# A change to a kernel

A Trainium2 kernel in Tile. Each change is traced through the code before it is run; then its result is given, and at the end why.

## The reference

~~~python
import jax, jax.numpy as jnp
from jax import lax
import numpy as np
D_MODEL = 1024
BATCH = 1
SEQ = 2048
DEPTH = 1
CONV_WIDTH = 3
CONV_DIM = D_MODEL
CONV_GROUPS = 8
SGU_DIM = D_MODEL
SGU_HEADS = 8
SGU_HEAD_DIM = SGU_DIM // SGU_HEADS
CHUNK = 128
N_BRANCHES = 2
D_FF = 4 * D_MODEL
IN_COLS = 3 * CONV_DIM + 2 * SGU_DIM + N_BRANCHES * D_MODEL
EPS = 1e-6
kernel_name = "hybrid_shortconv_chunked_sgu_block"
SPLIT_POINTS = [
    CONV_DIM,
    2 * CONV_DIM,
    3 * CONV_DIM,
    3 * CONV_DIM + SGU_DIM,
    3 * CONV_DIM + 2 * SGU_DIM,
    3 * CONV_DIM + 2 * SGU_DIM + D_MODEL,
]
def rms_norm(x, g):
    xf = x.astype(jnp.float32)
    y = xf * lax.rsqrt(jnp.mean(xf * xf, axis=-1, keepdims=True) + EPS)
    return (y * g.astype(jnp.float32)).astype(x.dtype)
def layer_norm(x, g, b):
    xf = x.astype(jnp.float32)
    mu = jnp.mean(xf, axis=-1, keepdims=True)
    xc = xf - mu
    var = jnp.mean(xc * xc, axis=-1, keepdims=True)
    y = xc * lax.rsqrt(var + EPS) * g.astype(jnp.float32) + b.astype(jnp.float32)
    return y.astype(x.dtype)
def causal_depthwise_conv(z, w):
    seq = z.shape[1]
    zp = jnp.pad(z, ((0, 0), (CONV_WIDTH - 1, 0), (0, 0)))
    y = w[0] * zp[:, 0:seq]
    for k in range(1, CONV_WIDTH):
        y = y + w[k] * zp[:, k:k + seq]
    return y
def chunked_spatial_gating(u, v, w_s, b_s, ln_g, ln_b):
    bsz, seq, _ = v.shape
    n_chunks = seq // CHUNK
    vn = layer_norm(v, ln_g, ln_b).reshape(bsz, n_chunks, CHUNK, SGU_HEADS, SGU_HEAD_DIM)
    causal_mask = jnp.tril(jnp.ones((CHUNK, CHUNK), dtype=w_s.dtype))
    mixed = jnp.einsum('hts,bnshd->bnthd', w_s * causal_mask, vn)
    mixed = mixed + jnp.transpose(b_s)[None, None, :, :, None]
    return u * mixed.reshape(bsz, seq, SGU_DIM)
def setup_inputs(seed: int = 0) -> dict:
    key = jax.random.key(seed)
    ks = jax.random.split(key, 14)
    f32 = jnp.float32
    x = jax.random.normal(ks[0], (BATCH, SEQ, D_MODEL), f32)
    norm_mix = 1.0 + 0.02 * jax.random.normal(ks[1], (DEPTH, D_MODEL), f32)
    w_in = jax.random.normal(ks[2], (DEPTH, D_MODEL, IN_COLS), f32) * D_MODEL ** -0.5
    conv_w = jax.random.normal(ks[3], (DEPTH, CONV_WIDTH, CONV_DIM), f32) * CONV_WIDTH ** -0.5
    sgu_w = jax.random.normal(ks[4], (DEPTH, SGU_HEADS, CHUNK, CHUNK), f32) * CHUNK ** -0.5
    sgu_b = 1.0 + 0.02 * jax.random.normal(ks[5], (DEPTH, SGU_HEADS, CHUNK), f32)
    sgu_ln_g = 1.0 + 0.02 * jax.random.normal(ks[6], (DEPTH, SGU_DIM), f32)
    sgu_ln_b = 0.02 * jax.random.normal(ks[7], (DEPTH, SGU_DIM), f32)
    w_out = jax.random.normal(ks[8], (DEPTH, D_MODEL, D_MODEL), f32) * D_MODEL ** -0.5
    norm_mlp = 1.0 + 0.02 * jax.random.normal(ks[9], (DEPTH, D_MODEL), f32)
    w_ff1 = jax.random.normal(ks[10], (DEPTH, D_MODEL, D_FF), f32) * D_MODEL ** -0.5
    w_ff2 = jax.random.normal(ks[11], (DEPTH, D_FF, D_MODEL), f32) * D_FF ** -0.5
    final_norm = 1.0 + 0.02 * jax.random.normal(ks[12], (D_MODEL,), f32)
    return {
        "x": x, "norm_mix": norm_mix, "w_in": w_in, "conv_w": conv_w,
        "sgu_w": sgu_w, "sgu_b": sgu_b, "sgu_ln_g": sgu_ln_g, "sgu_ln_b": sgu_ln_b,
        "w_out": w_out, "norm_mlp": norm_mlp, "w_ff1": w_ff1, "w_ff2": w_ff2,
        "final_norm": final_norm,
    }
def reference(x, norm_mix, w_in, conv_w, sgu_w, sgu_b, sgu_ln_g, sgu_ln_b,
              w_out, norm_mlp, w_ff1, w_ff2, final_norm):
    for l in range(DEPTH):
        h = rms_norm(x, norm_mix[l])
        proj = jnp.einsum('bsd,dc->bsc', h, w_in[l])
        c_gate, b_gate, a_in, u, v, g_a, g_b = jnp.split(proj, SPLIT_POINTS, axis=-1)
        y_a = b_gate * causal_depthwise_conv(c_gate * a_in, conv_w[l])
        y_b = chunked_spatial_gating(jax.nn.gelu(u), jax.nn.gelu(v), sgu_w[l], sgu_b[l],
                                     sgu_ln_g[l], sgu_ln_b[l])
        merged = jax.nn.sigmoid(g_a) * y_a + jax.nn.sigmoid(g_b) * y_b
        x = x + jnp.einsum('bsd,de->bse', merged, w_out[l])
        h = rms_norm(x, norm_mlp[l])
        hid = jnp.square(jax.nn.relu(jnp.einsum('bsd,df->bsf', h, w_ff1[l])))
        x = x + jnp.einsum('bsf,fd->bsd', hid, w_ff2[l])
    return rms_norm(x, final_norm)
_first_inputs = setup_inputs
def setup_inputs(seed=0):
    import zlib
    import numpy as np
    out = dict(_first_inputs(seed))
    spreads = {}
    factors = {'norm_mix': 2.697,
     'sgu_b': 35.988,
     'sgu_ln_g': 52.123,
     'sgu_ln_b': 54.375,
     'norm_mlp': 12.8,
     'final_norm': 8.237}
    for name, (base, spread) in spreads.items():
        noise = np.random.default_rng([zlib.crc32(name.encode()), seed]).standard_normal(out[name].shape)
        drawn = base * np.exp(spread * noise) if base else spread * noise
        out[name] = __import__('jax').numpy.asarray(drawn.astype(out[name].dtype))
    for name, factor in factors.items():
        out[name] = (out[name] * factor).astype(out[name].dtype)
    return out
_narrow_inputs = setup_inputs
def setup_inputs(seed=0):
    out = dict(_narrow_inputs(seed))
    wider = {'sgu_b': 3.86, 'sgu_ln_g': 4.08, 'sgu_ln_b': 4.08, 'final_norm': 3.21}
    for name, times in wider.items():
        mean = out[name].mean()
        out[name] = (mean + times * (out[name] - mean)).astype(out[name].dtype)
    return out
_drawn_inputs = setup_inputs
def setup_inputs(seed=0):
    import zlib
    import numpy as np
    out = dict(_drawn_inputs(seed))
    spreads = {}
    factors = {}
    for name, (base, spread) in spreads.items():
        noise = np.random.default_rng([zlib.crc32(name.encode()), seed]).standard_normal(out[name].shape)
        drawn = base * np.exp(spread * noise) if base else spread * noise
        out[name] = __import__('jax').numpy.asarray(drawn.astype(out[name].dtype))
    for name, factor in factors.items():
        out[name] = (out[name] * factor).astype(out[name].dtype)
    return out
~~~

## The kernel

This version passes the check below. Parts that the changes do not touch are left out, as marked.

~~~python
from contextlib import ExitStack
import concourse.bass as bass
import concourse.tile as tile
from concourse import mybir
from concourse.masks import make_identity
from concourse._compat import with_exitstack
F32 = mybir.dt.float32
F32R = mybir.dt.float32r
BF16 = mybir.dt.bfloat16
AF = mybir.ActivationFunctionType
ALU = mybir.AluOpType
P = 128
D = 1024
KT = D // P
EPS = 1e-6
HB = 512
BLK = 2 * HB
CH = HB // P
WARM = 20
NF = 32
NPAIR = NF // 2
ORDER = "1674253"
GROUP = {"1": "b", "6": "b", "7": "b", "4": "b", "2": "d", "5": "c", "3": "c"}
QUARTER = {"2": (0, 0), "3": (0, 1), "4": (1, 0), "5": (1, 1)}
C_SEG, B_SEG, A_SEG, U_SEG, V_SEG, GA_SEG, GB_SEG = range(7)
G_MIX, G_MLP, G_CONV, G_LN = 0, 1, 2, 5
@with_exitstack
def hybrid_block_kernel(
    ctx: ExitStack,
    tc: tile.TileContext,
    x: bass.AP,
# ... lines 32 to 37 left out
    sgu_ln_b: bass.AP,
    w_out: bass.AP,
    norm_mlp: bass.AP,
    w_ff1: bass.AP,
# ... lines 42 to 44 left out
):
    nc = tc.nc
    x, out = x[0], out[0]
    w_in, w_out, w_ff1, w_ff2 = w_in[0], w_out[0], w_ff1[0], w_ff2[0]
    S = x.shape[0]
    NBLK = S // BLK
    H = sgu_w.shape[1]
    lo, hi = slice(0, HB), slice(HB, D)
    def pool(name, bufs, **kw):
        return ctx.enter_context(tc.tile_pool(name=name, bufs=bufs, reuse_waits="tile", **kw))
    const = pool("const", 1)
    stat = pool("stat", 12)
    psum = ctx.enter_context(tc.tile_pool(name="psum", bufs=8, space=bass.MemoryType.PSUM))
# ... lines 58 to 62 left out
    count = [0]
    def nm(s):
        count[0] += 1
        return f"{s}_{count[0]}"
    def slot(dt=F32):
        return big.tile([P, D], dt, tag="big", name=nm("big"))
    def hf(dt=F32):
        return half.tile([P, HB], dt, tag="hf", name=nm("hf"))
    def rq():
        return rawq.tile([P, HB], F32, tag="rq", name=nm("rq"))
    def wtile():
        return wunit.tile([P, 2, HB], F32R, tag="wu", name=nm("wu"))
    def bank():
        return psum.tile([P, HB], F32, tag="ps", name=nm("ps"))
    def small(n):
        return stat.tile([P, n], F32, tag=f"st{n}", name=nm("st"))
    def held(place, dt=F32R):
        shape = [P, 2, CH, HB] if dt == F32R else [P, CH, D]
        return hold.tile(shape, dt, tag=f"hold{place}", name=nm("hold"))
    def add(o, a, b):
        nc.vector.tensor_tensor(o, a, b, ALU.add)
    def sub(o, a, b):
        nc.vector.tensor_tensor(o, a, b, ALU.subtract)
    def mul(o, a, b):
        nc.vector.tensor_tensor(o, a, b, ALU.mult)
    def copy(o, a):
        nc.scalar.activation(o, a, AF.Copy)
    def split(h, l, src):
        copy(h, src)
        sub(l, src, h.bitcast(F32))
    def split_new(src):
        u = wtile()
        split(u[:, 0, :], u[:, 1, :], src)
        return u
    def passes(ps, stat_of, mov_of, first, last, goes_on=False):
        for n, (a, b) in enumerate(((0, 0), (0, 1), (1, 0))):
            nc.tensor.matmul(
                ps,
                lhsT=stat_of(a),
                rhs=mov_of(b),
                start=first and n == 0,
                stop=last and n == 2,
                skip_group_check=goes_on,
            )
    ident = const.tile([P, P], F32, name="ident")
    make_identity(nc, ident)
    mhalf = const.tile([P, 1], F32, name="mhalf")
    nc.gpsimd.memset(mhalf, -0.5)
    junk = const.tile([P, D], BF16, name="junk")
    vecs = const.tile([P, 6 * KT], F32, name="vecs")
    zt = const.tile([P, 2, 2 + BLK], F32, name="zt")
    tails = const.tile([P, KT, 2], F32, name="tails")
    def dram(name, shape):
        return tc.dram_tile(shape, F32, name=name)
    blocks = range(NBLK)
    x1d = [[dram(f"x1d{b}_{i}", [P, D]) for i in range(2 * CH)] for b in blocks]
    h1d = [{p: dram(f"h1d{b}_{p}", [P, CH, HB]) for p in ORDER + "x"} for b in blocks]
    h2d = [{p: dram(f"h2d{b}_{p}", [P, CH, HB]) for p in ORDER} for b in blocks]
    mixd = [[dram(f"mixd{b}_{h}", [P, BLK]) for h in range(H)] for b in blocks]
    md = [{p: dram(f"md{b}_{p}", [P, CH, HB]) for p in ORDER} for b in blocks]
    hidd = [{p: dram(f"hidd{b}_{p}", [P, NPAIR, HB]) for p in ORDER} for b in blocks]
    sgd = [dram(f"sgd{i}", [P, D]) for i in range(3)]
    def vec(row, k):
        return vecs[:, row * KT + k : row * KT + k + 1]
    def load_vecs():
        rows = const.tile([6 * KT, P], F32, name="vec_rows")
# ... lines 129 to 136 left out
        ps = bank()
        nc.tensor.transpose(ps[:, : 6 * KT], rows, ident[: 6 * KT, : 6 * KT])
        nc.vector.tensor_copy(vecs, ps[:, : 6 * KT])
    def rstd_of(ssq):
        v = small(1)
        nc.vector.tensor_scalar(v, ssq, 1.0 / D, EPS, ALU.mult, ALU.add)
        r = small(1)
        nc.gpsimd.tensor_tensor(r, v, mhalf, ALU.pow)
        return r
    def rms_row(t):
        ssq = small(1)
        nc.scalar.activation(junk, t, AF.Square, accum_out=ssq)
        nc.vector.tensor_scalar(t, t, rstd_of(ssq), None, ALU.mult)
    def quarter_jobs(row_of, g_row, dst, first_too=False):
        st = {}
        def begin(i):
            t = slot()
            nc.sync.dma_start(out=t, in_=row_of(i))
            rms_row(t)
            st[i] = t
        def turned(i):
            t, a = st.pop(i), slot()
            for k0 in (0, CH):
                ps = bank()
                for k in range(CH):
                    nc.tensor.transpose(
                        ps[:, k * P : (k + 1) * P], t[:, (k0 + k) * P : (k0 + k + 1) * P], ident
                    )
                g = vecs[:, g_row * KT + k0 : g_row * KT + k0 + CH]
                nc.vector.tensor_tensor(
                    a[:, k0 * P : (k0 + CH) * P].rearrange("p (k t) -> p k t", k=CH),
                    ps.rearrange("p (k t) -> p k t", k=CH),
                    g.unsqueeze(2).to_broadcast([P, CH, P]),
                    ALU.mult,
                )
            st["a", i] = a
        def sums(r):
            a1, a2 = st.pop(("a", r)), st.pop(("a", r + CH))
            a11, a12, a21, a22 = a1[:, lo], a1[:, hi], a2[:, lo], a2[:, hi]
            def sink(p, a):
                nc.gpsimd.dma_start(out=dst[p][:, r, :], in_=a)
            sink("1", a11)
            s1, s2, s3, s4 = hf(), hf(), hf(), hf()
            add(s1, a21, a22)
            sub(s2, s1, a11)
            sink("6", s2)
            sub(s3, a11, a21)
            sink("7", s3)
            sink("4", a22)
            sink("2", a12)
            sink("5", s1)
            sub(s4, a12, s2)
            sink("3", s4)
            if first_too:
                sink("x", a21)
        out = []
        for r in range(CH):
            for i in (r, r + CH):
                out += [lambda i=i: begin(i), lambda i=i: turned(i)]
            out.append(lambda r=r: sums(r))
        return out
    def quarters(hq, src, p, place=None):
        parts = []
        def load():
            for r in range(CH):
                t = rq()
                nc.sync.dma_start(out=t, in_=src[p][:, r, :])
                parts.append(t)
        def prep():
            t = held(place or p)
            for r, part in enumerate(parts):
                tr = slice(r * P, (r + 1) * P)
                split(t[:, 0, :, tr], t[:, 1, :, tr], part.rearrange("p (k t) -> p k t", k=CH))
            hq[p] = t
        return load, prep
    def step(load, prep, run):
        return {"load": load, "prep": prep, "run": run, "before": []}
    def nothing():
        pass
    def bring(s, load, prep):
        f, g = s["load"], s["prep"]
        s["load"] = lambda: (load(), f())
        s["prep"] = lambda: (prep(), g())
    def drive(steps, loads_ahead, prep_ahead):
        nl, npre = 0, 0
        for s, st in enumerate(steps):
            while nl < min(len(steps), s + loads_ahead + 1):
                steps[nl]["load"]()
                nl += 1
            while npre < min(len(steps), s + prep_ahead + 1):
                steps[npre]["prep"]()
                npre += 1
            for f in st["before"]:
                f()
            st["run"]()
    def weight_sums(p, raw, st, keep):
        b11, b12, b21, b22 = raw
        if p == "6":
            sub(b11, b12, b11)
            sub(b12, b22, b12)
        if p == "6" or (p == "4" and not keep):
            t = hf()
            sub(t, b22, b11)
            st["t2"] = t
        if p == "4":
            sub(st["t2"], b21, st["t2"])
        return {
            "1": b11, "6": st.get("t2"), "7": b12, "4": st.get("t2"),
            "2": b21, "5": b11, "3": b22,
        }[p]
    def pair_steps(hq, cols, sink):
        raw, units, st = [], {}, {}
        def load():
            for n in range(2):
                for k in range(2):
                    t = rq()
                    src = cols[n][k * HB : (k + 1) * HB, :]
                    nc.sync.dma_start(
                        out=t.rearrange("p (k c) -> p k c", k=CH),
                        in_=src.rearrange("(k p) c -> p k c", p=P),
                    )
                    raw.append(t)
        def prep(p):
            b11, b21, b12, b22 = raw
            units[p] = split_new(weight_sums(p, (b11, b12, b21, b22), st, True))
        def run(p):
            first = p in "125"
            if first:
                st[GROUP[p]] = bank()
            ps = st[GROUP[p]]
            u, h = units.pop(p), hq[p]
            for k in range(CH):
                passes(
                    ps,
                    lambda a: u[:, a, k * P : (k + 1) * P],
                    lambda b: h[:, b, k, :],
                    first and k == 0,
                    k == CH - 1,
                    not first,
                )
            if p in "167":
                st["s" + p] = hf()
                copy(st["s" + p], ps)
            else:
                m, n = QUARTER[p]
                sink(m, n, ps, {"2": st["s1"], "3": st["s6"], "5": st["s7"], "4": None}[p])
        return {
            p: step(load if p == "1" else nothing, lambda p=p: prep(p), lambda p=p: run(p))
            for p in ORDER
        }
    def stagger(pairs):
        place = {}
        for i, pr in enumerate(pairs):
            for n, p in enumerate(ORDER):
                place[7 * i + 2 * n + 1] = pr[p]
        return [place[k] for k in sorted(place)]
    def plus(t, ps, addend):
        if addend is None:
            return ps
        add(t, ps, addend)
        return t
# ... lines 298 to 316 left out
    def turn_sgu():
        w3 = sg.pop("w3")
        sg["w"] = []
        for q in range(H // 4):
# ... lines 321 to 329 left out
            sg["w"].append(t)
    def sgu_product(h, parts):
        ps = bank()
        for c in range(2):
            o = ps[:, c * 2 * P : (c + 1) * 2 * P]
            r = sg["w"][(h + c) // 4][:, (h + c) % 4 * 2 * P : ((h + c) % 4 + 1) * 2 * P]
            for n, part in enumerate(parts):
                nc.tensor.matmul(o, lhsT=part(h + c), rhs=r, start=n == 0, stop=n == 1)
        return ps.rearrange("p (c a t) -> p c a t", c=2, a=2)
# ... lines 339 to 344 left out
        parts = [lambda g, v=v: v[:, g * P : (g + 1) * P] for v in (bh, bl)]
# ... lines 346 to 352 left out
    def reload_sgu():
        sg["w"] = []
        for q in range(2):
            t = slot(F32R)
            nc.sync.dma_start(out=t.bitcast(F32), in_=sgd[q])
            sg["w"].append(t)
        sg["bias"] = slot()
        nc.sync.dma_start(out=sg["bias"], in_=sgd[2])
    def ln_jobs(blk, m, gv, sums):
        st = {}
        def norm(i):
            t = gv[i]
            mu, nmu, ssq = small(1), small(1), small(1)
            add(mu, sums[:, 2 * i : 2 * i + 1], sums[:, 2 * i + 1 : 2 * i + 2])
            nc.vector.tensor_scalar(nmu, mu, -1.0 / D, None, ALU.mult)
            nc.vector.tensor_scalar(t, t, nmu, None, ALU.add)
            nc.scalar.activation(junk, t, AF.Square, accum_out=ssq)
            nc.vector.tensor_scalar(t, t, rstd_of(ssq), None, ALU.mult)
            vh, vl = slot(F32R), slot(F32R)
            split(vh, vl, t)
            gv[i] = None
            st[i] = (vh, vl)
        def mix(i, q):
            vh, vl = st[i]
            t = hf()
            t3 = t.rearrange("p (h t) -> p h t", h=4)
            for c in (0, 2):
                h = 4 * q + c
                parts = [lambda g, v=v: v[:, g * P : (g + 1) * P] for v in (vh, vl)]
                p4 = sgu_product(h, parts)
                for e in range(2):
                    g, o = vec(G_LN, h + e), t3[:, c + e, :]
                    b = sg["bias"][:, (h + e) * P : (h + e + 1) * P]
                    nc.vector.scalar_tensor_tensor(o, p4[:, e, 1, :], g, b, ALU.mult, ALU.add)
                    nc.vector.scalar_tensor_tensor(o, p4[:, e, 0, :], g, o, ALU.mult, ALU.add)
                    c0 = m * HB + i * P
                    nc.gpsimd.dma_start(out=mixd[blk][h + e][:, c0 : c0 + P], in_=o)
            if q == 1:
                st.pop(i)
        jobs = []
        for i in range(CH):
            jobs += [lambda i=i: norm(i), nothing, lambda i=i: mix(i, 0), lambda i=i: mix(i, 1)]
        return jobs
    def v_steps(blk, hq, done):
        steps = []
        for m in range(2):
            st = {}
            for h in range(2):
                for k in range(KT):
                    def load(k=k, h=h, r=[]):
                        t = rq()
                        c0 = V_SEG * D + h * HB
                        nc.sync.dma_start(out=t, in_=w_in[k * P : (k + 1) * P, c0 : c0 + HB])
                        return t
                    box = {}
                    def prep(box=box):
                        box["u"] = split_new(box.pop("raw"))
                    def run(m=m, h=h, k=k, box=box, st=st):
                        if h == 0 and k == 0:
                            st["gv"], st["sums"] = [None] * CH, small(2 * CH)
                        if k == 0:
                            st["banks"] = [bank() for _ in range(CH)]
                        u = box.pop("u")
                        a_of = hq[("12", "x4")[m][k // CH]]
                        for i in range(CH):
                            passes(
                                st["banks"][i],
                                lambda a: a_of[:, a, k % CH, i * P : (i + 1) * P],
                                lambda b: u[:, b, :],
                                k == 0,
                                k == KT - 1,
                            )
                        if k < KT - 1:
                            return
                        for i in range(CH):
                            if h == 0:
                                st["gv"][i] = slot()
                            nc.scalar.activation(
                                st["gv"][i][:, h * HB : (h + 1) * HB],
                                st["banks"][i],
                                AF.Gelu_apprx_tanh,
                                accum_out=st["sums"][:, 2 * i + h : 2 * i + h + 1],
                            )
                        if h == 1:
                            done(m, st["gv"], st["sums"])
                    steps.append(
                        step(lambda f=load, box=box: box.update(raw=f()), prep, run)
                    )
        return steps
    def in_steps(blk, hq):
        pairs = []
        for j in range(CH):
            st = {}
            def tok(m):
                return slice(m * HB, (m + 1) * HB)
            def ztok(m):
                return slice(2 + m * HB, 2 + (m + 1) * HB)
            def start(j=j, st=st):
                st["cs"] = [slot() for _ in range(2)]
                for n in range(2):
                    if blk == 0:
                        nc.gpsimd.memset(zt[:, n, 0:2], 0.0)
                    else:
                        nc.gpsimd.tensor_copy(zt[:, n, 0:2], tails[:, j + CH * n, :])
            def c_sink(m, n, ps, a, st=st):
                o = st["cs"][n][:, tok(m)]
                if a is None:
                    copy(o, ps)
                else:
                    add(o, ps, a)
            def a_sink(m, n, ps, a, j=j, st=st):
                z, c = zt[:, n, ztok(m)], st["cs"][n][:, tok(m)]
                mul(z, plus(z, ps, a), c)
                if (m, n) == QUARTER[ORDER[-1]]:
                    st.pop("cs")
                    st["y"] = [slot() for _ in range(2)]
                    for e in range(2):
                        y, k = st["y"][e], j + CH * e
# ... lines 471 to 473 left out
                        for w in (1, 2):
                            nc.vector.scalar_tensor_tensor(
                                y, zt[:, e, w : w + BLK], vec(G_CONV + w, k), y, ALU.mult, ALU.add
                            )
                        if blk + 1 < NBLK:
                            nc.gpsimd.tensor_copy(tails[:, k, :], zt[:, e, BLK : BLK + 2])
            def b_sink(m, n, ps, a, st=st):
                y = st["y"][n][:, tok(m)]
                mul(y, y, plus(hf() if a is not None else None, ps, a))
            def gate(act, name, last, m, n, ps, a, j=j, st=st):
                t = hf()
                nc.scalar.activation(t, plus(t, ps, a), act)
                o = st[name][n][:, tok(m)]
                mul(o, o, t)
                if last and (m, n) == QUARTER[ORDER[-1]]:
                    finish(j, st)
            def load_mix(j=j, st=st):
                st["mix"] = [slot() for _ in range(2)]
                for n in range(2):
                    nc.gpsimd.dma_start(out=st["mix"][n], in_=mixd[blk][j + CH * n])
            def finish(j, st):
                y1, y2 = st.pop("y")
                m1, m2 = st.pop("mix")
                add(y1, y1, m1)
                add(y2, y2, m2)
                a11, a21, a12, a22 = y1[:, lo], y1[:, hi], y2[:, lo], y2[:, hi]
                s1, s2, s3, s4 = m1[:, lo], m1[:, hi], m2[:, lo], m2[:, hi]
                add(s1, a21, a22)
                sub(s3, a11, a21)
                sub(s2, s1, a11)
                sub(s4, a12, s2)
                for p, src in zip(ORDER, (a11, s2, s3, a22, a12, s1, s4)):
                    nc.gpsimd.dma_start(out=md[blk][p][:, j, :], in_=src)
            def u_gate(*a, last, j=j, st=st, gate=gate):
                gate(AF.Gelu_apprx_tanh, "mix", last, *a)
            def ga_gate(*a, last, gate=gate):
                gate(AF.Sigmoid, "y", last, *a)
            def gb_gate(*a, last, gate=gate):
                gate(AF.Sigmoid, "mix", last, *a)
            def with_last(f, last):
                return lambda m, n, ps, a: f(m, n, ps, a, last=last)
            if j % 2 == 0:
                order = [
                    (C_SEG, c_sink), (A_SEG, a_sink), (U_SEG, with_last(u_gate, False)),
                    (B_SEG, b_sink), (GA_SEG, with_last(ga_gate, False)),
                    (GB_SEG, with_last(gb_gate, True)),
                ]
            else:
                order = [
                    (C_SEG, c_sink), (A_SEG, a_sink), (GB_SEG, with_last(gb_gate, False)),
# ... lines 524 to 526 left out
            for n, (seg, sink) in enumerate(order):
                cols = [
                    w_in[:, seg * D + (j + CH * e) * P : seg * D + (j + CH * e + 1) * P]
                    for e in range(2)
                ]
                pr = pair_steps(hq, cols, sink)
                if n == 0:
                    pr["4"]["before"].append(start)
                if n == 2:
                    pr["7"]["before"].append(load_mix)
                pairs.append(pr)
        return stagger(pairs)
    def row_steps(a_src, w, rows_of, nk, i0, x1, places, finish):
        wrows, hid, banks, units, hraw = ({}, {}), {}, {}, {}, {}
        np_ = (nk + CH - 1) // CH
        def load(p, n):
            if p in "16":
                e = "16".index(p)
                if n % CH == 0:
                    wrows[e][n // CH] = held(places[e][n // CH], F32)
                r0 = rows_of(i0 + n)[e]
                nc.sync.dma_start(out=wrows[e][n // CH][:, n % CH, :], in_=w[r0 : r0 + P, :])
            t = rq()
            nc.sync.dma_start(out=t, in_=a_src[p][:, i0 + n, :])
            hraw[p, n] = t
        def prep(p, n):
            if n % CH == 0:
                hid[p, n // CH] = held(places[2]())
            h = hid[p, n // CH]
            split(h[:, 0, n % CH, :], h[:, 1, n % CH, :], hraw.pop((p, n)))
            w1 = wrows[0][n // CH][:, n % CH, :]
            raw = (w1[:, lo], w1[:, hi], None, None)
            if p != "1":
                w2 = wrows[1][n // CH][:, n % CH, :]
                raw = raw[:2] + (w2[:, lo], w2[:, hi])
            units[p, n] = split_new(weight_sums(p, raw, {}, False))
        def run(p, n):
            first = p in "125"
            if first and n == 0:
                banks[GROUP[p]] = [bank() for _ in range(CH)]
            u = units.pop((p, n))
            h = hid[p, n // CH]
            for r in range(CH):
                passes(
                    banks[GROUP[p]][r],
                    lambda a: h[:, a, n % CH, r * P : (r + 1) * P],
                    lambda b: u[:, b, :],
                    first and n == 0,
                    n == nk - 1,
                    not first,
                )
            if n < nk - 1:
                return
            for r in range(CH):
                m, c = {"1": (0, 0), "6": (0, 1), "7": (1, 1)}.get(p) or QUARTER[p]
                t = x1[r + m * CH][:, c * HB : (c + 1) * HB]
                add(t, banks[GROUP[p]][r], t)
                if p not in "167":
                    finish(r + m * CH, c)
        return [
            step(
                lambda p=p, n=n: load(p, n),
                lambda p=p, n=n: prep(p, n),
                lambda p=p, n=n: run(p, n),
            )
            for p in ORDER
            for n in range(nk)
        ]
    def rows_in(x1, src):
        for i in range(2 * CH):
            x1[i] = slot()
            nc.sync.dma_start(out=x1[i], in_=src(i))
    def rotate(names):
        k = [0]
        def nxt():
            k[0] += 1
            return names[(k[0] - 1) % len(names)]
        return nxt
    def out_steps(blk, nxt):
        x1, halves = [None] * (2 * CH), set()
        def finish(i, h):
            if (i, 1 - h) in halves:
                nc.gpsimd.dma_start(out=x1d[blk][i], in_=x1[i])
                x1[i] = None
            halves.add((i, h))
        steps = row_steps(
            md[blk], w_out, lambda i: (i * P, (i + CH) * P), CH, 0, x1, ("1", "6", nxt), finish
        )
        r0 = blk * BLK
        steps[1]["before"].append(
            lambda: rows_in(x1, lambda i: x[r0 + i * P : r0 + (i + 1) * P, :])
        )
        return steps
    def ff1_steps(blk, hq):
        def one(i):
            st = {}
            def sink(m, n, ps, a):
                if not st:
                    st["m"] = [slot(), slot()]
                t = st["m"][n][:, m * HB : (m + 1) * HB]
                nc.scalar.activation(t, plus(t, ps, a), AF.Relu)
                nc.scalar.activation(t, t, AF.Square)
                if (m, n) != QUARTER[ORDER[-1]]:
                    return
                m1, m2 = st["m"]
                a11, a21, a12, a22 = m1[:, lo], m1[:, hi], m2[:, lo], m2[:, hi]
                s12, s34 = slot(), slot()
                s1, s2, s3, s4 = s12[:, lo], s12[:, hi], s34[:, lo], s34[:, hi]
                add(s1, a21, a22)
                sub(s3, a11, a21)
                sub(s2, s1, a11)
                sub(s4, a12, s2)
                for p, src in zip(ORDER, (a11, s2, s3, a22, a12, s1, s4)):
                    nc.gpsimd.dma_start(out=hidd[blk][p][:, i, :], in_=src)
            return sink
        return stagger(
            [
                pair_steps(
                    hq, [w_ff1[:, (2 * i + n) * P : (2 * i + n + 1) * P] for n in range(2)], one(i)
                )
                for i in range(NPAIR)
            ]
        )
    def ff2_steps(blk, nxt):
        x1, fs = [None] * (2 * CH), {}
        sums = {}
        def finish(i, h):
            if not sums:
                sums["t"] = small(2 * CH)
                sums["fin"] = slot()
                nc.sync.dma_start(out=sums["fin"], in_=final_norm.partition_broadcast(P))
            fin = sums["fin"]
            t = x1[i]
            th = t[:, h * HB : (h + 1) * HB]
            ssq = small(1)
            nc.scalar.activation(junk[:, :HB], th, AF.Square, accum_out=ssq)
            mul_fin = lambda: mul(th, th, fin[:, h * HB : (h + 1) * HB])
            if i not in fs:
                fs[i] = sums["t"][:, i : i + 1]
                nc.vector.tensor_scalar(fs[i], ssq, 1.0 / D, EPS, ALU.mult, ALU.add)
                mul_fin()
                return
            v, r = small(1), small(1)
            nc.vector.scalar_tensor_tensor(v, ssq, 1.0 / D, fs[i], ALU.mult, ALU.add)
            nc.gpsimd.tensor_tensor(r, v, mhalf, ALU.pow)
            mul_fin()
            r0 = blk * BLK + i * P
            nc.scalar.activation(t[:, lo], t[:, lo], AF.Copy, scale=r)
            nc.scalar.dma_start(out=out[r0 : r0 + P, lo], in_=t[:, lo])
            nc.vector.tensor_scalar(t[:, hi], t[:, hi], r, None, ALU.mult)
            nc.scalar.dma_start(out=out[r0 : r0 + P, hi], in_=t[:, hi])
        steps = []
        for chunk in range(2):
            nk = NPAIR // 2
            steps += row_steps(
                hidd[blk],
                w_ff2,
                lambda i: (2 * i * P, (2 * i + 1) * P),
                nk,
                chunk * nk,
                x1,
                ("16", "72", nxt),
                finish if chunk == 1 else lambda i, h: None,
            )
        steps[2]["before"].append(lambda: rows_in(x1, lambda i: x1d[blk][i]))
        return steps
    wz = wtile()
    nc.vector.memset(wz.bitcast(F32), 0.0)
    ps = bank()
    for _ in range(WARM):
        nc.tensor.matmul(ps, lhsT=wz[:, 0, :P], rhs=wz[:, 0, :], start=True, stop=True)
    hqs = [{} for _ in blocks]
    h0, first = hqs[0], {}
    def first_rows(m):
        t = held("67"[m], F32)
        for i in range(CH):
            r0 = m * HB + i * P
            nc.sync.dma_start(out=t[:, i, :], in_=x[r0 : r0 + P, :])
        first["rows", m] = t
    def first_norm(m):
        for i in range(CH):
            rms_row(first["rows", m][:, i, :])
    def first_turn(m, k):
        t = first["rows", m]
        p = ("12", "x4")[m][k // CH]
        if k % CH == 0:
            h0[p] = held("3" if p == "x" else p)
        ps = bank()
        for i in range(CH):
            nc.tensor.transpose(ps[:, i * P : (i + 1) * P], t[:, i, k * P : (k + 1) * P], ident)
        g = vec(G_MIX, k)
        hh, hl = h0[p][:, 0, k % CH, :], h0[p][:, 1, k % CH, :]
        nc.scalar.activation(hh, ps, AF.Copy, scale=g)
        nc.vector.scalar_tensor_tensor(hl, ps, g, hh.bitcast(F32), ALU.mult, ALU.subtract)
        if m == 0:
            a = hf()
        else:
            if k % 2 == 0:
                first["pair"] = slot()
            a = first["pair"][:, (k % 2) * HB : (k % 2 + 1) * HB]
        nc.scalar.activation(a, ps, AF.Copy, scale=g)
        first[p, k % CH] = a
    def first_sums(k):
        a11, a12, a21, a22 = [first.pop((p, k)) for p in "12x4"]
        add(a22, a21, a22)
        sub(a21, a11, a21)
        sub(a11, a22, a11)
        sub(a12, a12, a11)
        first["4", k] = a12
        for p, a in (("6", a11), ("7", a21), ("5", a22)):
            if k == 0:
                h0[p] = held(p)
            split(h0[p][:, 0, k, :], h0[p][:, 1, k, :], a)
    def first_last():
        h0["3"] = held("3")
        for k in range(CH):
            split(h0["3"][:, 0, k, :], h0["3"][:, 1, k, :], first.pop(("4", k)))
    first_rows(0)
    load_vecs()
    late = {}
    def done(blk):
        def f(m, gv, sums):
            late[blk, m] = ln_jobs(blk, m, gv, sums)
        return f
    def at(steps, n, f):
        steps[n]["before"].append(f)
    def spread(steps, n0, every, count, jobs_of):
        for i in range(count):
            at(steps, int(n0 + i * every), lambda i=i: jobs_of()[i]())
    phases = []
    for blk in blocks:
        hq = hqs[blk]
        v, inn = v_steps(blk, hq, done(blk)), in_steps(blk, hq)
        if blk == 0:
            for k in range(2, KT):
                at(v, k - 1, lambda k=k: first_turn(0, k))
            at(v, 1, lambda: first_rows(1))
            at(v, 2, lambda: load_sgu())
            at(v, 6, lambda: first_norm(1))
            at(v, 7, turn_sgu)
            at(v, 9, sgu_bias)
            for k in range(KT):
                at(v, 10 + k // 2, lambda k=k: first_turn(1, k))
            for k in range(CH):
                at(v, 15 + 3 * k, lambda k=k: first_sums(k))
            bring(inn[0], nothing, nothing)
            at(inn, 0, first_last)
        else:
            at(v, 0, reload_sgu)
            for n, (p, place) in enumerate((("1", None), ("2", None), ("x", "3"), ("4", None))):
                bring(v[n * 4 + (n > 1) * 8], *quarters(hq, h1d[blk], p, place))
            for n, p in enumerate("675"):
                bring(v[22 + 3 * n], *quarters(hq, h1d[blk], p))
            bring(inn[4], *quarters(hq, h1d[blk], "3"))
        spread(v, 17, 0.9, 16, lambda blk=blk: late[blk, 0])
        spread(inn, 0, 0.8, 16, lambda blk=blk: late[blk, 1])
        if blk + 1 < NBLK:
            r0 = (blk + 1) * BLK
            jobs = quarter_jobs(
                lambda i, r0=r0: x[r0 + i * P : r0 + (i + 1) * P, :], G_MIX, h1d[blk + 1], True
            )
            spread(inn, 44, 5, len(jobs), lambda jobs=jobs: jobs)
        phases += v + inn
    def h2_jobs(blk):
        return quarter_jobs(lambda i: x1d[blk][i], G_MLP, h2d[blk])
    hqs = [{} for _ in blocks]
    outs = [out_steps(blk, rotate("74253")) for blk in blocks]
    ff1s = [ff1_steps(blk, hqs[blk]) for blk in blocks]
    for blk in blocks:
        for n, p in enumerate(ORDER):
            bring(ff1s[blk][(0, 1, 2, 3, 4, 6, 8)[n]], *quarters(hqs[blk], h2d[blk], p))
    jobs = h2_jobs(0)
    spread(outs[1], 1, 0.8, len(jobs), lambda jobs=jobs: jobs)
    jobs2 = h2_jobs(1)
    spread(ff1s[0], 16, 4, len(jobs2), lambda: jobs2)
    for ph in outs + ff1s + [ff2_steps(blk, rotate("453")) for blk in blocks]:
        phases += ph
    first_norm(0)
    for k in range(2):
        first_turn(0, k)
    drive(phases, 8, 3)
_INS = [
    "x", "norm_mix", "w_in", "conv_w", "sgu_w", "sgu_b", "sgu_ln_g", "sgu_ln_b",
    "w_out", "norm_mlp", "w_ff1", "w_ff2", "final_norm",
]
def kernel(**inputs):
# ... lines 813 to 820 left out
    for name in _INS:
        a = _np.ascontiguousarray(inputs[name])
        arrays[f"in_{name}_dram"] = a
        args.append(
            nc.dram_tensor(
# ... lines 826 to 829 left out
    args.append(nc.dram_tensor("out_dram", shape, F32, kind="ExternalOutput").ap())
# ... lines 831 to 836 left out
~~~

## The check

Each version is built for the chip and then run in the instruction-level simulator with its race detector on. The run must end, and the outputs must be finite and agree with the reference within bounds. A version can fail by a data race, a semaphore race, a deadlock, NaN or inf, wrong values, a read of memory that it has not written, or a refusal by the build. The simulator fills memory that was never written with NaN and refuses most reads of bytes that still belong to an earlier tile. Tile gives a tile its slot at its first write; tiles of one tag take their slots in the order in which the code first writes them, while other ready work may be reordered; a deadlock over slots is found when the kernel is built.

## Change 1, to the kernel above

~~~diff
--- before.py
+++ after.py
@@ -21,7 +21,12 @@
 NPAIR = NF // 2
 ORDER = "1674253"
 GROUP = {"1": "b", "6": "b", "7": "b", "4": "b", "2": "d", "5": "c", "3": "c"}
+ROW_ORDER = "1265734"
 QUARTER = {"2": (0, 0), "3": (0, 1), "4": (1, 0), "5": (1, 1)}
+ROW_QUARTERS = {
+    "1": ((0, 0),), "2": ((0, 0),), "6": ((0, 1),), "5": ((1, 1), (0, 1)),
+    "7": ((1, 1),), "3": ((0, 1),), "4": ((1, 0),),
+}
 C_SEG, B_SEG, A_SEG, U_SEG, V_SEG, GA_SEG, GB_SEG = range(7)
 G_MIX, G_MLP, G_CONV, G_LN = 0, 1, 2, 5
 @with_exitstack
@@ -189,24 +194,23 @@
             sink("3", s4)
             if first_too:
                 sink("x", a21)
-        out = []
-        for r in range(CH):
-            for i in (r, r + CH):
-                out += [lambda i=i: begin(i), lambda i=i: turned(i)]
-            out.append(lambda r=r: sums(r))
-        return out
+        return begin, turned, sums
     def quarters(hq, src, p, place=None):
         parts = []
         def load():
-            for r in range(CH):
-                t = rq()
-                nc.sync.dma_start(out=t, in_=src[p][:, r, :])
+            for q in range(2):
+                t = slot()
+                r = src[p][:, 2 * q : 2 * q + 2, :]
+                nc.sync.dma_start(out=t.rearrange("p (r c) -> p r c", r=2), in_=r)
                 parts.append(t)
         def prep():
             t = held(place or p)
-            for r, part in enumerate(parts):
-                tr = slice(r * P, (r + 1) * P)
-                split(t[:, 0, :, tr], t[:, 1, :, tr], part.rearrange("p (k t) -> p k t", k=CH))
+            for q, part in enumerate(parts):
+                a, b = [
+                    t[:, e, :, 2 * q * P : 2 * (q + 1) * P].rearrange("p k (r t) -> p r k t", r=2)
+                    for e in range(2)
+                ]
+                split(a, b, part.rearrange("p (r k t) -> p r k t", r=2, k=CH))
             hq[p] = t
         return load, prep
     def step(load, prep, run):
@@ -389,10 +393,7 @@
                     nc.gpsimd.dma_start(out=mixd[blk][h + e][:, c0 : c0 + P], in_=o)
             if q == 1:
                 st.pop(i)
-        jobs = []
-        for i in range(CH):
-            jobs += [lambda i=i: norm(i), nothing, lambda i=i: mix(i, 0), lambda i=i: mix(i, 1)]
-        return jobs
+        return norm, mix
     def v_steps(blk, hq, done):
         steps = []
         for m in range(2):
@@ -540,8 +541,8 @@
         wrows, hid, banks, units, hraw = ({}, {}), {}, {}, {}, {}
         np_ = (nk + CH - 1) // CH
         def load(p, n):
-            if p in "16":
-                e = "16".index(p)
+            if p in "12":
+                e = "12".index(p)
                 if n % CH == 0:
                     wrows[e][n // CH] = held(places[e][n // CH], F32)
                 r0 = rows_of(i0 + n)[e]
@@ -561,14 +562,14 @@
                 raw = raw[:2] + (w2[:, lo], w2[:, hi])
             units[p, n] = split_new(weight_sums(p, raw, {}, False))
         def run(p, n):
-            first = p in "125"
-            if first and n == 0:
-                banks[GROUP[p]] = [bank() for _ in range(CH)]
+            first = p in "1253"
+            if n == 0:
+                banks[p] = [bank() for _ in range(CH)] if first else banks["1"]
             u = units.pop((p, n))
             h = hid[p, n // CH]
             for r in range(CH):
                 passes(
-                    banks[GROUP[p]][r],
+                    banks[p][r],
                     lambda a: h[:, a, n % CH, r * P : (r + 1) * P],
                     lambda b: u[:, b, :],
                     first and n == 0,
@@ -578,31 +579,32 @@
             if n < nk - 1:
                 return
             for r in range(CH):
-                m, c = {"1": (0, 0), "6": (0, 1), "7": (1, 1)}.get(p) or QUARTER[p]
-                t = x1[r + m * CH][:, c * HB : (c + 1) * HB]
-                add(t, banks[GROUP[p]][r], t)
-                if p not in "167":
-                    finish(r + m * CH, c)
+                for m, c in ROW_QUARTERS[p]:
+                    t = x1[r + m * CH][:, c * HB : (c + 1) * HB]
+                    add(t, banks[p][r], t)
+                    if p in "2734":
+                        finish(r + m * CH, c)
         return [
             step(
                 lambda p=p, n=n: load(p, n),
                 lambda p=p, n=n: prep(p, n),
                 lambda p=p, n=n: run(p, n),
             )
-            for p in ORDER
+            for p in ROW_ORDER
             for n in range(nk)
         ]
-    def rows_in(x1, src):
-        for i in range(2 * CH):
-            x1[i] = slot()
-            nc.sync.dma_start(out=x1[i], in_=src(i))
+    def rows_in(x1, src, m, place=None):
+        t = None if place is None else held(place, F32)
+        for i in range(CH):
+            x1[m * CH + i] = slot() if t is None else t[:, i, :]
+            nc.sync.dma_start(out=x1[m * CH + i], in_=src(m * CH + i))
     def rotate(names):
         k = [0]
         def nxt():
             k[0] += 1
             return names[(k[0] - 1) % len(names)]
         return nxt
-    def out_steps(blk, nxt):
+    def out_steps(blk, w_at, nxt, rows_at):
         x1, halves = [None] * (2 * CH), set()
         def finish(i, h):
             if (i, 1 - h) in halves:
@@ -610,12 +612,15 @@
                 x1[i] = None
             halves.add((i, h))
         steps = row_steps(
-            md[blk], w_out, lambda i: (i * P, (i + CH) * P), CH, 0, x1, ("1", "6", nxt), finish
+            md[blk], w_out, lambda i: (i * P, (i + CH) * P), CH, 0, x1, (w_at[0], w_at[1], nxt), finish
         )
         r0 = blk * BLK
-        steps[1]["before"].append(
-            lambda: rows_in(x1, lambda i: x[r0 + i * P : r0 + (i + 1) * P, :])
-        )
+        for m in range(2):
+            steps[(1, 6)[m]]["before"].append(
+                lambda m=m: rows_in(
+                    x1, lambda i: x[r0 + i * P : r0 + (i + 1) * P, :], m, rows_at[m]
+                )
+            )
         return steps
     def ff1_steps(blk, hq):
         def one(i):
@@ -685,10 +690,13 @@
                 nk,
                 chunk * nk,
                 x1,
-                ("16", "72", nxt),
+                ("14", "25", nxt),
                 finish if chunk == 1 else lambda i, h: None,
             )
-        steps[2]["before"].append(lambda: rows_in(x1, lambda i: x1d[blk][i]))
+        for m in range(2):
+            steps[(4, 12)[m]]["before"].append(
+                lambda m=m: rows_in(x1, lambda i: x1d[blk][i], m)
+            )
         return steps
     wz = wtile()
     nc.vector.memset(wz.bitcast(F32), 0.0)
@@ -750,10 +758,28 @@
         return f
     def at(steps, n, f):
         steps[n]["before"].append(f)
-    def spread(steps, n0, every, count, jobs_of):
-        for i in range(count):
-            at(steps, int(n0 + i * every), lambda i=i: jobs_of()[i]())
+    def at_jobs(steps, n0, every, lag, jobs):
+        begin, turned, sums = jobs
+        for n in range(2 * CH):
+            i = n // 2 + CH * (n % 2)
+            s = n0 + int(n * every)
+            at(steps, s, lambda i=i: begin(i))
+            at(steps, s + lag, lambda i=i: turned(i))
+            if n % 2:
+                at(steps, s + lag + 1, lambda r=n // 2: sums(r))
+    def at_mixes(steps, n0, every, lag, jobs_of):
+        for i in range(CH):
+            at(steps, n0 + i * every, lambda i=i: jobs_of()[0](i))
+            for q in range(2):
+                at(steps, n0 + i * every + lag + q, lambda i=i, q=q: jobs_of()[1](i, q))
     phases = []
+    def weave(steps):
+        if phases:
+            tail, head = phases[-4:], steps[:4]
+            phases[-4:] = [f for ab in zip(tail, head) for f in ab]
+            phases.extend(steps[4:])
+        else:
+            phases.extend(steps)
     for blk in blocks:
         hq = hqs[blk]
         v, inn = v_steps(blk, hq, done(blk)), in_steps(blk, hq)
@@ -769,38 +795,55 @@
                 at(v, 10 + k // 2, lambda k=k: first_turn(1, k))
             for k in range(CH):
                 at(v, 15 + 3 * k, lambda k=k: first_sums(k))
-            bring(inn[0], nothing, nothing)
-            at(inn, 0, first_last)
+            at(inn, 4, first_last)
         else:
             at(v, 0, reload_sgu)
             for n, (p, place) in enumerate((("1", None), ("2", None), ("x", "3"), ("4", None))):
                 bring(v[n * 4 + (n > 1) * 8], *quarters(hq, h1d[blk], p, place))
             for n, p in enumerate("675"):
-                bring(v[22 + 3 * n], *quarters(hq, h1d[blk], p))
-            bring(inn[4], *quarters(hq, h1d[blk], "3"))
-        spread(v, 17, 0.9, 16, lambda blk=blk: late[blk, 0])
-        spread(inn, 0, 0.8, 16, lambda blk=blk: late[blk, 1])
+                bring(v[19 + 3 * n], *quarters(hq, h1d[blk], p))
+            bring(inn[5], *quarters(hq, h1d[blk], "3"))
+        at_mixes(v, 17, 3, 4, lambda blk=blk: late[blk, 0])
+        at_mixes(inn, 4, 2, 4, lambda blk=blk: late[blk, 1])
         if blk + 1 < NBLK:
             r0 = (blk + 1) * BLK
             jobs = quarter_jobs(
                 lambda i, r0=r0: x[r0 + i * P : r0 + (i + 1) * P, :], G_MIX, h1d[blk + 1], True
             )
-            spread(inn, 44, 5, len(jobs), lambda jobs=jobs: jobs)
-        phases += v + inn
+            at_jobs(inn, 44, 11, 8, jobs)
+        weave(v)
+        weave(inn)
     def h2_jobs(blk):
         return quarter_jobs(lambda i: x1d[blk][i], G_MLP, h2d[blk])
     hqs = [{} for _ in blocks]
-    outs = [out_steps(blk, rotate("74253")) for blk in blocks]
+    nxt_g = rotate("673")
+    outs = [
+        out_steps(0, "16", rotate("7425"), (None, None)),
+        out_steps(1, "74", rotate("3162162"), ("5", "3")),
+    ]
     ff1s = [ff1_steps(blk, hqs[blk]) for blk in blocks]
     for blk in blocks:
         for n, p in enumerate(ORDER):
-            bring(ff1s[blk][(0, 1, 2, 3, 4, 6, 8)[n]], *quarters(hqs[blk], h2d[blk], p))
-    jobs = h2_jobs(0)
-    spread(outs[1], 1, 0.8, len(jobs), lambda jobs=jobs: jobs)
-    jobs2 = h2_jobs(1)
-    spread(ff1s[0], 16, 4, len(jobs2), lambda: jobs2)
-    for ph in outs + ff1s + [ff2_steps(blk, rotate("453")) for blk in blocks]:
-        phases += ph
+            load, prep = quarters(hqs[blk], h2d[blk], p)
+            s = ff1s[blk][(0, 1, 2, 3, 4, 6, 8)[n]]
+            if blk == 0:
+                at(outs[1], min(27, 20 + n), load)
+                bring(s, nothing, prep)
+            elif n < 2:
+                at(ff1s[0], 7 * NPAIR - 10 + n, load)
+                bring(s, nothing, prep)
+            else:
+                bring(s, load, prep)
+    begin, turned, sums = h2_jobs(0)
+    for n, s in enumerate((8, 9, 10, 11, 16, 17, 18, 19)):
+        i = n // 2 + CH * (n % 2)
+        at(outs[1], (2, 3, 5, 6, 10, 11, 12, 13)[n], lambda i=i: begin(i))
+        at(outs[1], s, lambda i=i: turned(i))
+        if n % 2:
+            at(outs[1], s, lambda r=n // 2: sums(r))
+    at_jobs(ff1s[0], 16, 10, 6, h2_jobs(1))
+    for ph in outs + ff1s + [ff2_steps(blk, nxt_g) for blk in blocks]:
+        weave(ph)
     first_norm(0)
     for k in range(2):
         first_turn(0, k)
~~~

### Trace

1. Hunks in order.
 - Constants: adds `ROW_ORDER`, `ROW_QUARTERS`.
 - `quarter_jobs` returns `begin, turned, sums`.
 - `quarters` loads two `big` tiles instead of four `rq` tiles; `split` gets 4-D views.
 - `ln_jobs` returns `norm, mix`.
 - `row_steps`: `w2` loads at "2", the `banks` are keyed by product, and the order is 1265734.
 - `rows_in` loads half the rows, possibly into a `hold` tag.
 - `out_steps`, `ff2_steps`: new places and hook indices.
 - `spread` becomes `at_jobs` and `at_mixes`; `weave` interleaves four steps at each phase edge.
 - Block loop: `first_last` moves to inn[4]; mixes and quarters move.
 - Tail: h2 loads and jobs move, and rotations change.

2. Row algebra. Does 1265734 still form the right quarters? `weight_sums` changes `b11`, `b12` only at "6". "1" reads `b11` and "2" reads `b21` before that. "5" and "7" read the changed `b11` and `b12`, "3" reads `b22`, and "4" rebuilds `t = b22 - b11` then `b21 - t`, since `keep` is False. `banks["1"]` holds P1, then P1+P6, then +P7, then +P4. The adds give (0,0)=P1+P2; (0,1)=P1+P6, +P5, +P3; (1,1)=P5, +(P1+P6+P7); (1,0)=P1+P6+P7+P4. `finish` at 2, 7, 3, 4 is each quarter's last add. The algebra closes.

3. PSUM. Four banks stay with "1"; "2", "5", "3" take the other four in turn. `turned` needs an extra bank; in outs[1] it sits at steps 8 to 11 and 16 to 19, which are products "6" and "7", when only `banks["1"]` is held. At a weave the tail "4" holds four and the next head "1" takes four, eight in all. `start` is set only for a product's own banks at n == 0, and each such bank is a separate 2 KiB bank, so no group clears another's bits, in line with the Trainium skill's PSUM page on zero regions.

4. `quarters` view. The tile `t` holds r = 2q, 2q+1, each 512 wide. The destination slice is `2*q*P : 2*(q+1)*P` of each k, seen as p r k t, and the source is the same p r k t. Sizes are 128x2x4x128 on both sides. The old element mapping is kept.

5. `first_last` at inn[4]. Its `held("3")` replaces "x". "x" is read for k < 4 only, the last at v step 16+8+3 = 27. The weave runs v28, i0, v29, i1, v30, i2, v31, i3, i4, so all "x" reads come earlier. Four `hf` tiles live longer: with s1, s6, s7 and pair 1's `t2` the count is 8. `first_turn(0, k)` for k = 0..7 already keeps eight `hf` tiles at once before `first_sums(0)`, so that pool has at least eight. It closes.

6. `big` slots in v. At step 23: 3 for sgu, 2 old `gv`, 4 for two vh/vl pairs less the `gv` freed by `norm(2)`, and 2 `first["pair"]` slots give about 10 before four new `gv` tiles. `first_sums(3)` at 24 and `mix(1, 1)` at 25 free four of them. The old outs[1] needed 8 rows plus a1, t, a2 = 11. The pool size line is left out; no cycle is shown here.

7. Mix timing in inn. `load_mix` reads `mixd[blk][j + CH * n]`, a whole [P, 1024] DRAM tile. Are all eight 128-column pieces written before it for j = 0?
 - `stagger` places pair i, product n at `7 * i + 2 * n + 1`. Pair 0: 1,3,5,7,9,11,13. Pair 1: 8,10,...,20. Pair 2: 15,17,19,...
 - The sorted order is 1,3,5,7,8,9,10,... so a place from 7 to 168 has index place - 4.
 - `if n == 2: pr["7"]["before"].append(load_mix)`: pair 2, product index 2, is place 19, index 15.
 - The first mixes: `at_mixes(inn, 4, 2, 4, ...)` gives i = 0 norm at 4, mix at 8 and 9. A middle one, i = 2: norm 8, mix 12 and 13. The last, i = 3: norm 10, mix at 14 (q=0) and 4+6+4+1 = 15 (q=1).

8. Both fall on inn[15], so the order inside its `before` list decides. `in_steps` builds the list and appends `load_mix` while making the pairs; `inn` exists before `at_mixes(inn, ...)` runs, and `at` does `steps[n]["before"].append(f)`. `stagger` and `weave` pass on the same dicts. `drive` runs `for f in st["before"]: f()`. Thus the list is `load_mix`, then `mix(3, 1)`.

9. Which bytes are these? `mix(3, 1)` has q = 1, h = 4 and 6, e = 0, 1, so heads 4 to 7, at `c0 = m * HB + i * P` = 512 + 384 = 896. `load_mix` with j = 0 reads heads 0 and 4. Head 0 is complete after `mix(3, 0)` at 14. Head 4 lacks columns 896 to 1023. Could another write supply them? `mixd` is written only in `mix`, each block has its own tiles, and the m = 0 calls write columns 0 to 511. In the previous code the sixteenth job was at int(15 * 0.8) = 12, ahead of index 15.

10. Could scheduling put the write first? Tile derives dependencies from the traced order: the read is traced first, so the later write must wait for it (a write after a read). It therefore orders the wrong way rather than rescuing the load. This holds in both blocks, since each uses its own `mixd` tiles.

11. Consequence. For blk 0, the load for `st["mix"][1][:, 896:1024]` reads the NaN fill of the DRAM tile. If the load passes, `u_gate` does `mul(o, o, t)` on it, then `finish` adds it into `y2`, and from there it enters `md` and every product that uses a22. Finite values cannot return through multiply or add.

12. Remaining places, briefly. `at_jobs(inn, 44, 11, 8, jobs)` ends at 44+77+9 = 130, inside 168 steps. `at_jobs(ff1s[0], 16, 10, 6, ...)` ends at 93 of 112. The h2 quarter loads at outs[1] steps 20 to 26 follow the last `sums` at 19; hooks on 19 run before them. The blk 1 loads at 102 and 103 also follow 93. `hold` places in outs[1] ("7", "4", rows "5" and "3") are not in its rotation "3162162" until "3" recurs; its slot count was not followed to the end.

13. Weighing. The early read of head 4's last 128 columns is certain on every schedule, and comes early in block 0. Possible slot cycles in the late phases are unproven. By cause this is a read of never-written DRAM; since that read meets the simulator's NaN fill and no earlier tile's bytes are involved, it is forecast to show as NaN on the way to the output, with a refusal of the unwritten read as the near alternative.

Verdict before the run: it produces NaN or inf (chance of passing: 4 in 100).

### Result

The version produced NaN or inf.

~~~text
NonfiniteError: mixd0_4_144 has 16384 nan elements, 12.5%
~~~

## Trying a fix

Step 9 found it: `mixd0_4` is block 0, head 4, and 16384 elements are 128 partitions by columns 896 to 1023, one eighth of the tile. `mix(3, 1)` must precede `load_mix` on inn[15]; lag 3 puts it on inn[14] and leaves the norms in place.

~~~diff
--- before.py
+++ after.py
@@ -805,5 +805,5 @@
             bring(inn[5], *quarters(hq, h1d[blk], "3"))
         at_mixes(v, 17, 3, 4, lambda blk=blk: late[blk, 0])
-        at_mixes(inn, 4, 2, 4, lambda blk=blk: late[blk, 1])
+        at_mixes(inn, 4, 2, 3, lambda blk=blk: late[blk, 1])
         if blk + 1 < NBLK:
             r0 = (blk + 1) * BLK
~~~

The last mix moves to 4 + 6 + 3 + 1 = 14, so all of head 4 is written before the load on inn[15], in both blocks. Each `vh`/`vl` pair is freed one step earlier, which eases the `big` slots. The first mix moves to inn[7], where it takes one more `hf` tile and one bank for a short time. The failing version already built, so a new slot cycle looks unlikely; a later fault hidden by the NaN remains possible. Chance of passing: 88 in 100.

The patched version passed the check.

The run confirms that the last mix on inn[14] ahead of `load_mix` on inn[15] passes the check; the patched version was not run on a chip. The patch cures the fault. It gives up one step of the distance between each m = 1 norm and its mixes in `inn`, and the margin before the load is one step. The `big`, `hf` and bank peaks in the forecast were not measured. Each call of `mix` asks for two banks in turn, one per `sgu_product`, not the one bank that the try counted. The printed code shows no second place to mend.

## Why change 1 failed

The deciding rule comes from the code and Tile's traced dependencies: a write traced after a read cannot feed that read. Before the change the sixteenth job sat at int(15 * 0.8) = 12, three steps ahead of the load, so the spacing of the jobs alone protected it. A chip would be harmed too (not run): the load would take whatever the DRAM held, and the output would be wrong.

The trace in hindsight. The forecast was right. Steps 7 to 9 decided it: index 15 for both hooks, the append order, and columns 896 to 1023 of head 4 all recount. The path through `u_gate` in step 11 follows from the code; the message itself names only the DRAM tile, so it shows no spread. One clause of step 12 is false: `"3"` does not recur in `"3162162"`. It is the first name, taken by the held tile of product "1", and the rotation's seven names serve the seven products once each; the rows take `"3"` afterwards, at step 6 of `outs[1]`. The verdict does not rest on it.

Step 5 closed the `hf` count without the pool's size line, by comparison with the eight tiles that `first_turn` already holds; step 6 could not close the `big` count, because that size line is left out. Step 12 left the `hold` rotation in `outs[1]` open. The patched version keeps those places and rotations and passes, so no build deadlock arises there.

To carry over. When producer and consumer jobs hang on a step list by separate index formulas, compare each consumer's index with that of the last producer of the bytes it reads, and on a tie check which was appended first.
